# A change to a kernel

A Trainium2 kernel in raw Bass. Each change is traced through the code before it is run; then its result is given, and at the end why.

## The inputs

From the reference program:

~~~python
D_MODEL = 1024
BATCH = 1
SEQ = 512
DEPTH = 1
DEC_BATCH = 1
DEC_SEQ = 64
PAST_LEN = 1024
CHUNK = 64
EPS = 1e-6
WINDOW = 128
A_HEADS = 8
A_KV_HEADS = 2
A_HEAD_DIM = 64
A_GROUP = A_HEADS // A_KV_HEADS
A_WIDTH = A_HEADS * A_HEAD_DIM
A_KV_WIDTH = A_KV_HEADS * A_HEAD_DIM
B_HEADS = 4
B_KEY_DIM = 128
B_VAL_DIM = 128
B_KEY_WIDTH = B_HEADS * B_KEY_DIM
B_WIDTH = B_HEADS * B_VAL_DIM
MIX_WIDTH = A_WIDTH + B_WIDTH
N_IN = A_WIDTH + 2 * A_KV_WIDTH + 2 * B_KEY_WIDTH + 2 * B_WIDTH
N_GROUPS = 4
EXPERTS_PER_GROUP = 4
N_EXPERTS = N_GROUPS * EXPERTS_PER_GROUP
TOP_K = 2
D_EXPERT = 256
kernel_name = "hybrid_swa_sink_hgrn2_hmoe_stream_step"
_drawn_inputs = setup_inputs
def setup_inputs(seed: int = 0) -> dict:
    key = jax.random.key(seed)
    ks = jax.random.split(key, 24)
    f32 = jnp.float32
    w_hist = min(WINDOW, PAST_LEN)
    nrm = lambda k, shape, scale: jax.random.normal(k, shape, f32) * scale
    return {
        "x_prompt": nrm(ks[0], (BATCH, SEQ, D_MODEL), 1.0),
        "x_sample": nrm(ks[1], (DEC_BATCH, DEC_SEQ, D_MODEL), 1.0),
        "cache_k": nrm(ks[2], (DEPTH, DEC_BATCH, w_hist, A_KV_HEADS, A_HEAD_DIM), 1.0),
        "cache_v": nrm(ks[3], (DEPTH, DEC_BATCH, w_hist, A_KV_HEADS, A_HEAD_DIM), 1.0),
        "state_hgrn": nrm(ks[4], (DEPTH, DEC_BATCH, B_HEADS, B_KEY_DIM, B_VAL_DIM), 0.5),
        "norm1_g": 1.0 + nrm(ks[5], (DEPTH, D_MODEL), 0.05),
        "w_in": nrm(ks[6], (DEPTH, D_MODEL, N_IN), D_MODEL ** -0.5),
        "attn_sink": nrm(ks[7], (DEPTH, A_HEADS), 0.5),
        "lower_bounds": nrm(ks[8], (DEPTH + 1, B_KEY_WIDTH), 0.1),
        "hgrn_norm_g": 1.0 + nrm(ks[9], (DEPTH, B_WIDTH), 0.05),
        "w_o": nrm(ks[10], (DEPTH, MIX_WIDTH, D_MODEL), MIX_WIDTH ** -0.5),
        "norm2_g": 1.0 + nrm(ks[11], (DEPTH, D_MODEL), 0.05),
        "w_router_group": nrm(ks[12], (DEPTH, D_MODEL, N_GROUPS), D_MODEL ** -0.5),
        "b_router_group": nrm(ks[13], (DEPTH, N_GROUPS), 0.01),
        "w_router_expert": nrm(ks[14], (DEPTH, N_GROUPS, D_MODEL, EXPERTS_PER_GROUP), D_MODEL ** -0.5),
        "b_router_expert": nrm(ks[15], (DEPTH, N_GROUPS, EXPERTS_PER_GROUP), 0.01),
        "w_gate": nrm(ks[16], (DEPTH, N_EXPERTS, D_MODEL, D_EXPERT), D_MODEL ** -0.5),
        "w_up": nrm(ks[17], (DEPTH, N_EXPERTS, D_MODEL, D_EXPERT), D_MODEL ** -0.5),
        "w_down": nrm(ks[18], (DEPTH, N_EXPERTS, D_EXPERT, D_MODEL), D_EXPERT ** -0.5),
        "final_norm_g": 1.0 + nrm(ks[19], (D_MODEL,), 0.05),
    }
def setup_inputs(seed=0):
    import zlib
    import numpy as np
    out = dict(_drawn_inputs(seed))
    spreads = {}
    factors = {'attn_sink': 5.756, 'b_router_group': 4.888, 'b_router_expert': 8.0}
    for name, (base, spread) in spreads.items():
        noise = np.random.default_rng([zlib.crc32(name.encode()), seed]).standard_normal(out[name].shape)
        drawn = base * np.exp(spread * noise) if base else spread * noise
        out[name] = __import__('jax').numpy.asarray(drawn.astype(out[name].dtype))
    for name, factor in factors.items():
        out[name] = (out[name] * factor).astype(out[name].dtype)
    return out
~~~

## The kernel

This version passes the check below. Parts that the changes do not touch are left out, as marked.

~~~python
from contextlib import ExitStack
import numpy as np
import concourse.bass as bass
from concourse import mybir
ALU = mybir.AluOpType
ACT = mybir.ActivationFunctionType
AX = mybir.AxisListType
F32 = mybir.dt.float32
F32R = mybir.dt.float32r
I32 = mybir.dt.int32
P = 128
D = 1024
KC = D // P
SEQ, DEC = 512, 64
TOK = SEQ + DEC
NT = (TOK + P - 1) // P
PROMPT_TILES = SEQ // P
CHUNK = 64
NCHUNK = TOK // CHUNK
WINDOW = 128
HEADS, KV, HD = 8, 2, 64
GROUP = HEADS // KV
KVW = KV * HD
BH, BK = 4, 128
BW = BH * BK
EPS = 1e-6
NG, EPG = 4, 4
NE = NG * EPG
# ... lines 29 to 32 left out
UNROLL = 4
BLOCKS = NE + MAX_OVER
AHEAD = UNROLL
COLS = (BLOCKS + AHEAD + 1) // 2 * 2
# ... lines 37 to 40 left out
W_GROUPS = [(F0, BW), (K0, 2 * KVW), (Q0, BW), (I0, BW), (QB0, BW), (G0, BW)]
RING = 2
HALF = TOK // 2
EARLY = NCHUNK + 2
def rows_of(t):
    return min(P, TOK - t * P)
def window(c):
    odd = c % 2
    sample = c == NCHUNK - 1
    lo = CHUNK * odd if sample or c >= 2 else P
    hi = P + CHUNK + CHUNK * odd
    start = SEQ if sample else (c - 2) * CHUNK + lo - CHUNK * odd
    return lo, hi, CHUNK * odd, start
# ... lines 54 to 57 left out
def program(nc, io):
    ctx = ExitStack()
    with ctx:
        def sem(name):
            return ctx.enter_context(nc.semaphore(name))
        def sems(name, n):
            return [sem(f"{name}{i}") for i in range(n)]
# ... lines 65 to 70 left out
        ident = place("ident", [P, P])
        ones = place("ones", [P, P])
        earlier = place("earlier", [P, P])
# ... lines 74 to 84 left out
        g2_bc = place("g2_bc", [P, D])
        ng_bc = place("ng_bc", [P, BW])
        w_route = place("w_route", [P, KC, NG + NE])
        b_route = place("b_route", [P, NG + NE])
        sink_bc = place("sink_bc", [P, GROUP])
# ... lines 90 to 93 left out
        small = place("small", [P, 8, 2, GROUP])
        logits = place("logits", [P, NT, NG + NE])
        before = place("before", [P, NT, NE])
# ... lines 97 to 100 left out
        table = place("table", [P, COLS], I32)
        table_tok = place("table_tok", [P, COLS], I32)
        now_tok = place("now_tok", [P, UNROLL, 1], I32)
        now_pair = place("now_pair", [P, UNROLL, 1], I32)
# ... lines 105 to 128 left out
        bias = place("bias", [P, GROUP, WINDOW + CHUNK])
        qbd_at = cursor[0]
        qbd = place("qbd", [P, 2, GROUP, P])
        s_buf = place("s_buf", [P, 2, GROUP, 2 * P])
        pt_at = cursor[0]
        pt = place("pt", [P, 2, 2, GROUP * P])
# ... lines 135 to 140 left out
        x = at("x", [P, NT, D], F32, x_at)
        after_small = x_at + NT * D * 4
# ... lines 143 to 146 left out
        x_first = at("x_first", [P, NT, D], F32, x_first_at)
        w_lo_q = at("w_lo_q", [P, KC, 512], F32R, x_first_at)
        qa = at("qa", [P, GROUP, TOK], F32, gg_at)
        hT_both = at("hT_both", [P, KC, 2 * DEC], F32R, wo_at)
        wo_raw = at("wo_raw", [P, KC, 512], F32, x_at)
        wo_hi = [(wo_hi_top, 2),
                 (at("wo_hi_q", [P, 2, 512], F32R, qbd_at), 2),
                 (at("wo_hi_p", [P, 2, 512], F32R, pt_at + 2 * GROUP * P * 4), 2),
# ... lines 155 to 164 left out
        gf_bc = g2_bc
# ... lines 166 to 172 left out
        junk = kf_flat[:, 0:D]
# ... lines 174 to 186 left out
        xg = place("xg", [P, UNROLL, D])
# ... lines 188 to 193 left out
        y = place("y", [P, 2, D])
        y_end = cursor[0]
        picks = at("picks", [P, NT, 2, NE], F32, kout_at)
        both = at("both", [P, NT, NE], F32, kout_at + NT * 2 * NE * 4)
# ... lines 198 to 220 left out
        we_d = [place(f"we_d{i}", [P, 2, D]) for i in range(UNROLL)]
        gu_hi.append(place("gu_hi1", [P, 2, KC, FE], F32R))
        assert cursor[0] <= nc.sbuf_usable_end
        cursor[0] = after_weights
        pair = place("pair", [P, NT, 2 * D])
        assert cursor[0] <= nc.sbuf_usable_end
# ... lines 227 to 238 stand in the diff
        ssq_ready, rstd_ready, hn_ready, turned, hT_act, hT_dve = (
            sem(n) for n in ("ssq_ready", "rstd_ready", "hn_ready", "turned", "hT_act", "hT_dve"))
        proj_ready, proj_act, proj_dve = (sem(n) for n in ("proj_ready", "proj_act", "proj_dve"))
        f_ready, logf_ready = sem("f_ready"), sem("logf_ready")
        lb_exp, lb_diff = sem("lb_exp"), sem("lb_diff")
        cache_turned, cache_taken, qf_ready, gg_ready = (
            sem(n) for n in ("cache_turned", "cache_taken", "qf_ready", "gg_ready"))
        qbd_ready, scores_ready, scores_taken, negm_ready, exp_done, p_ready = (
            sem(n) for n in ("qbd_ready", "scores_ready", "scores_taken", "negm_ready", "exp_done", "p_ready"))
        p_turned, pt_act, pt_dve, pv_done, o_taken = (
            sem(n) for n in ("p_turned", "pt_act", "pt_dve", "pv_done", "o_taken"))
        kout_turned, kout_ready = sem("kout_turned"), sem("kout_ready")
        half_copied, half_added = sem("half_copied"), sem("half_added")
        v_turned, v_ready = sem("v_turned"), sem("v_ready")
        cum_ready, cum_exp, hops_ready, inner_ready, at_ready, state_ready = (
            sem(n) for n in ("cum_ready", "cum_exp", "hops_ready", "inner_ready", "at_ready", "state_ready"))
        rec_sum, osq_ready, ro_ready, rec_ready, rec_turned, rec_taken = (
            sem(n) for n in ("rec_sum", "osq_ready", "ro_ready", "rec_ready", "rec_turned", "rec_taken"))
        out_ready, x2_ready, ssq2_ready, rstd2_ready, h2_ready = (
            sem(n) for n in ("out_ready", "x2_ready", "ssq2_ready", "rstd2_ready", "h2_ready"))
        h2_stored = sems("h2_stored", NT)
        h2_turned, h2T_act, h2T_dve, logits_ready, logits_taken = (
            sem(n) for n in ("h2_turned", "h2T_act", "h2T_dve", "logits_ready", "logits_taken"))
        route_diff, route_exp, picks_ready, rank_ready, hot_ready, slots_ready = (
            sem(n) for n in ("route_diff", "route_exp", "picks_ready", "rank_ready", "hot_ready", "slots_ready"))
        over_hot_ready, over_slots_ready, over_ready = (
            sem(n) for n in ("over_hot_ready", "over_slots_ready", "over_ready"))
        k_stored, v_stored = sem("k_stored"), sem("v_stored")
        table_ready, steer_ready, xg_clear = sem("table_ready"), sem("steer_ready"), sem("xg_clear")
        expert_in, down_in = sems("expert_in", UNROLL), sems("down_in", UNROLL)
        gathered, stored = sems("gathered", UNROLL), sems("stored", 2)
        col_copied, dma_cleared = sem("col_copied"), sem("dma_cleared")
        x_turned_a, x_turned_b, xT_act, xT_dve, gu_ready, silu_ready, hh_ready = (
            sem(n) for n in ("x_turned_a", "x_turned_b", "xT_act", "xT_dve", "gu_ready", "silu_ready", "hh_ready"))
# ... lines 273 to 279 stand in the diff
        groups = []
        for t in range(NT):
            groups.append(("f", t, "act"))
        groups += [("k", 0, "dve"), ("k", 1, "dve")]
        groups += [("v", 0, "act"), ("v", 1, "act")]
        groups += [("q", i, "act" if i % 2 else "dve") for i in range(2 * GROUP)]
# ... lines 286 to 292 left out
        for n, (_, _, who) in enumerate(groups):
# ... lines 294 to 296 left out
        for n, (kind, _, _) in enumerate(groups):
# ... lines 298 to 317 left out
        def w_raw(k, c):
            raw = w_slot(k)[:, c, 0:w_columns(k)]
            if k < len(W_GROUPS) and W_GROUPS[k][0] == Q0:
                return raw.rearrange("p (b m d) -> p m b d", b=KV, m=GROUP)
# ... lines 322 to 324 left out
        def w_split(k, v):
            if k < len(W_GROUPS) and W_GROUPS[k][0] == Q0:
                return v.rearrange("p (m b d) -> p m b d", b=KV, m=GROUP)
# ... lines 328 to 332 left out
        halved = [n for n, (kind, t, _) in enumerate(groups) if kind in "fig" and t == NT - 1]
# ... lines 334 to 337 left out
        def bank(b, n=512):
# ... lines 339 to 343 left out
        def tok(t):
            return slice(t * P, t * P + rows_of(t))
# ... lines 346 to 348 left out
        def _(sp):
            def store_out(t):
                sp.wait_ge(final_ready, t + 1)
                dst = io["y_p"][tok(t), :] if t < PROMPT_TILES else io["y_s"]
                sp.dma_start(dst, pair[0:rows_of(t), t, 0:D]).then_inc(out_stored, 16)
            def w_group(k):
                if k < len(W_GROUPS):
                    a, n = W_GROUPS[k]
                    sp.dma_start(w_slot(k)[:, :, 0:n],
                                 io["w_in"][:, a:a + n].rearrange("(c p) n -> p c n", p=P)).then_inc(w_in[k], 16)
                else:
                    cols = slice(512 * (k - len(W_GROUPS)), 512 * (k - len(W_GROUPS)) + 512)
                    att = io["w_o"][0:HEADS * HD, cols].rearrange("(b m d) n -> b d m n", b=KV, m=GROUP)
                    for b in range(KV):
                        sp.dma_start(w_slot(k)[b * HD:(b + 1) * HD, 0:GROUP, :], att[b]).then_inc(w_in[k], 16)
                    sp.dma_start(w_slot(k)[:, GROUP:KC, :],
                                 io["w_o"][HEADS * HD:, cols].rearrange("(h p) n -> p h n", p=P)).then_inc(w_in[k], 16)
            for t in range(NT):
                src = io["x_p"][tok(t), :] if t < PROMPT_TILES else io["x_s"]
                sp.dma_start(x_first[0:rows_of(t), t, :], src).then_inc(x_in[t], 16)
                if t == 0:
                    sp.dma_start(g1_bc, io["g1"].partition_broadcast(P)).then_inc(g1_in, 16)
                    for part in range(2):
                        rows = slice(part * KC // 2, (part + 1) * KC // 2)
                        sp.dma_start(w_slot(0)[:, rows, :], io["w_in"][:, F0:F0 + BW].rearrange(
                            "(c p) n -> p c n", p=P)[:, rows, :]).then_inc(w_first[part], 16)
                if t == 1:
                    sp.dma_start(lb_t[:, :], io["lower"].rearrange("a k -> (a k)").partition_broadcast(P)).then_inc(
                        lb_in, 16)
# ... lines 378 to 393 stand in the diff
            sp.dma_start(io["v_win_s"][0:CHUNK, :], io["cache_v"][CHUNK:WINDOW, :]).then_inc(out_stored, 16)
            for k in range(RING, len(W_GROUPS) + 2):
                sp.wait_ge(proj_ready, last_of[min(k - RING, len(W_GROUPS) - 2)] + 1)
                w_group(k)
                if k == 3:
                    sp.wait_ge(v_ready, 2)
                    sp.dma_start(io["v_win_p"], V[:, PROMPT_TILES - 1, :]).then_inc(v_stored, 16)
                    sp.dma_start(io["v_win_s"][CHUNK:WINDOW, :], V[0:DEC, 5, :]).then_inc(v_stored, 16)
            sp.wait_ge(kout_ready, 1)
            sp.dma_start(io["k_win_p"], kout[:, 0, :]).then_inc(k_stored, 16)
            sp.dma_start(io["k_win_s"][CHUNK:WINDOW, :], kout[0:DEC, 1, :]).then_inc(k_stored, 16)
            sp.dma_start(s_sample[:, :].rearrange("k (h v) -> k h v", h=BH),
                         io["state"].rearrange("h k v -> k h v")).then_inc(s_in, 16)
# ... lines 407 to 413 stand in the diff
            def expert_parts(slot, e):
                gate, up = (we_gu[slot][:, i, :, :] for i in range(2))
                for dst, src in ((gate, io["w_gate"]), (up, io["w_up"]), (we_d[slot][:, :, :], io["w_down"])):
                    v = src[bass.ds(e, 1), :, :] if not isinstance(e, int) else src[e:e + 1, :, :]
                    yield dst, v.rearrange("e (p c) n -> p (e c) n", p=P)
            def expert(slot, e, first=0, last=3):
                for part, (dst, src) in list(enumerate(expert_parts(slot, e)))[first:last]:
                    sp.dma_start(dst, src).then_inc(expert_in[slot] if part < 2 else down_in[slot], 16)
# ... lines 422 to 424 left out
            sp.dma_start(io["state_p"].rearrange("h k v -> k h v"),
# ... lines 426 to 428 left out
            sp.dma_start(io["state_s"].rearrange("h k v -> k h v"),
# ... lines 430 to 455 left out
            with sp.If(turns > NE // UNROLL):
                with sp.Fori(0, turns - NE // UNROLL) as i:
                    for slot in range(UNROLL):
                        sp.wait_ge(y_ready, NE - UNROLL + UNROLL * i + slot + 1)
                        e = sp.value_load(steer[0:1, bass.ds(UNROLL * i + slot + 1, 1)], min_val=0, max_val=NE - 1)
                        expert(slot, e)
            for par in range(2):
# ... lines 463 to 469 stand in the diff
        @block.gpsimd
        def _(pool):
            done = [0]
            def chain(ins):
# ... lines 474 to 478 left out
            chain(pool.memset(ident[:, :], 0.0))
            pool.affine_select(out=ident[:, :], in_=ident[:, :], compare_op=ALU.not_equal, fill=1.0, base=0,
                               pattern=[[-1, P]], channel_multiplier=1).then_inc(consts, 1)
            def rstd(which, t, n, scale, waited, signal, src=None, dst=None, rows=P):
                pool.wait_ge(waited, t + 1)
                src = stats[:, which, t:t + 1] if src is None else src
# ... lines 485 to 487 left out
                chain(pool.tensor_scalar(ms[0:rows, at:at + n], src[0:rows], scale, EPS, ALU.mult, ALU.add))
                pool.tensor_tensor(dst[0:rows], ms[0:rows, at:at + n], neghalf[0:rows, 0:n], ALU.pow).then_inc(signal, 1)
            rstd(0, 0, 1, 1.0 / D, ssq_ready, rstd_ready)
# ... lines 491 to 493 left out
            chain(pool.memset(causal[0:CHUNK, CHUNK:P], 0.0))
            chain(pool.memset(decay_m[:, 0, :], 0.0))
            for c in range(2):
                part = decay_m[c * CHUNK:(c + 1) * CHUNK, 0, c * CHUNK:(c + 1) * CHUNK]
                chain(pool.memset(part, 1.0))
                chain(pool.affine_select(out=part, in_=part, compare_op=ALU.is_ge, fill=0.0, base=CHUNK // 2,
                                         pattern=[[0, CHUNK]], channel_multiplier=-1))
# ... lines 501 to 505 left out
            chain(pool.memset(tail_m[CHUNK:P, 0:CHUNK], 0.0))
# ... lines 507 to 510 left out
            for t in range(1, NT):
                rstd(0, t, 1, 1.0 / D, ssq_ready, rstd_ready, rows=rows_of(t))
            base = rt[:, :, :].rearrange("p a b -> p (a b)")[:, 0:WINDOW + CHUNK]
            for b in range(KV):
                chain(pool.iota(base[b * CHUNK:(b + 1) * CHUNK, :], pattern=[[-1, WINDOW + CHUNK]], base=WINDOW,
# ... lines 516 to 519 left out
            for b in range(KV):
                for m in range(GROUP):
                    slope = 2.0 ** (-8.0 * (m + GROUP * b + 1) / HEADS)
                    rows = slice(b * CHUNK, (b + 1) * CHUNK)
                    chain(pool.tensor_scalar(bias[rows, m, :], base[rows, :], -slope, None, ALU.mult))
            pool.sem_inc(bias_ready, 1)
# ... lines 526 to 540 left out
            for c in range(NCHUNK):
                if c >= 2:
                    pool.wait_ge(scores_ready, c - 1)
                for b in range(KV):
                    rows = slice(b * HD, (b + 1) * HD)
                    pool.tensor_copy(qbd[rows, c % 2, :, b * CHUNK:(b + 1) * CHUNK],
                                     qa[rows, :, c * CHUNK:(c + 1) * CHUNK]).then_inc(qbd_ready, 1)
                    pool.wait_ge(qbd_ready, KV * c + b + 1)
            for t in range(NT):
                rstd(0, t, BH, 1.0 / BK, osq_ready, ro_ready, osq[:, :], ro[:, :], rows_of(t))
                if t:
                    rstd(1, t - 1, 1, 1.0 / D, ssq2_ready, rstd2_ready)
            rstd(1, NT - 1, 1, 1.0 / D, ssq2_ready, rstd2_ready, rows=rows_of(NT - 1))
# ... lines 554 to 556 left out
            for par in range(2):
                cols = slice(par * 512, par * 512 + 512)
                pool.dma_start(gf_bc[:, cols], io["gf"][cols].partition_broadcast(P)).then_inc(stored[par], 16)
# ... lines 560 to 563 left out
            def gather(slot, tokens):
                pool.indirect_dma_start(
                    xg[:, slot, :], None, h2_dram, bass.IndirectOffsetOnAxis(ap=tokens, axis=0),
                    bounds_check=TOK - 1, oob_is_err=False).then_inc(gathered[slot], 16)
            def scatter(slot, pairs):
                pool.indirect_dma_start(
                    y_dram, bass.IndirectOffsetOnAxis(ap=pairs, axis=0),
# ... lines 571 to 575 left out
            for s in range(UNROLL):
# ... lines 577 to 580 left out
                scatter(s, table[:, s:s + 1])
            pool.wait_ge(over_ready, 1)
            pool.wait_ge(steer_ready, 1)
            turns = pool.value_load(steer[0:1, 0:1], min_val=NE // UNROLL, max_val=BLOCKS // UNROLL)
            with pool.Fori(1, turns) as i:
                for slot in range(UNROLL):
# ... lines 587 to 600 stand in the diff
        @block.scalar
        def _(act):
            def square_sum(t, which, signal):
                r = rows_of(t)
                if t:
# ... lines 606 to 608 left out
            def h_high(t):
                act.wait_ge(turned, t + 1)
                r = rows_of(t)
                for half in range(2):
                    act.activation(hT_hi[:, 4 * half:4 * half + 4, tok(t)],
# ... lines 614 to 626 left out
            def first_squares(t):
                act.wait_ge(x_in[t], 16)
                square_sum(t, 0, ssq_ready)
            def empty(n):
                kind, t, _ = groups[n]
                act.wait_ge(proj_ready, n + 1)
                b = n % 2
                if n in halved:
                    act.activation(half_home(n), ps[DEC:P, b, :], ACT.Copy).then_inc(half_copied, 1)
                    act.wait_ge(half_added, halved.index(n) + 1)
                    if kind == "i":
                        act.sem_inc(proj_act, 1)
# ... lines 639 to 666 left out
            for n in range(first_filler):
                if groups[n][2] == "act":
                    empty(n)
                kind, index, _ = groups[n]
# ... lines 671 to 687 left out
            def exps(c):
                lo, hi, _, _ = window(c)
# ... lines 690 to 692 left out
                for m in range(GROUP):
# ... lines 694 to 700 left out
            def cum_exps(t):
                r = rows_of(t)
                qin, kin, qex, _, kdec, _ = hgrn_buffers(t)
# ... lines 704 to 712 left out
            def rec_squares(t):
                r = rows_of(t)
                act.wait_ge(rec_sum, t + 1)
                for h in range(BH):
                    cols = slice(h * BK, (h + 1) * BK)
                    last = act.activation(logf[0:r, t, cols], ps[0:r, 5, cols], ACT.Square,
# ... lines 719 to 748 left out
            def mix_high(t):
# ... lines 750 to 753 left out
                act.activation(mix_hi[:, 0:BH, 0:r], mixT[:, 0:BH, tok(t)], ACT.Copy).then_inc(mix_hi_done, 1)
# ... lines 755 to 792 left out
            act.sem_inc(y_act, 2)
# ... lines 794 to 831 left out
            for t in range(NT):
                r = rows_of(t)
                act.wait_ge(sum_ready, 2 * t + 2)
                act.activation(pair[0:r, t, D:2 * D], x[0:r, t, :], ACT.Square,
                               accum_out=stats[0:r, 2, t:t + 1]).then_inc(ssq3_ready, 1)
        @block.vector
        def _(dve):
# ... lines 839 to 850 left out
            def h_low(t):
                r = rows_of(t)
                for half in range(2):
# ... lines 854 to 858 left out
                    last = dve.tensor_tensor(
                        (hT_lo_a, hT_lo_b)[half][:, :, tok(t)],
                        bank(2 + 2 * (t % 3) + half).rearrange("p (c t) -> p c t", c=4)[:, :, 0:r],
                        hT_hi[:, 4 * half:4 * half + 4, tok(t)].bitcast(F32), ALU.subtract)
# ... lines 863 to 869 left out
            dve.wait_ge(g1_in, 16)
# ... lines 871 to 875 left out
            dve.wait_ge(lb_in, 16)
# ... lines 877 to 906 left out
            def empty(n):
                kind, i, _ = groups[n]
# ... lines 909 to 922 left out
            dve.memset(s_buf[:, 1, :, 0:CHUNK], 0.0).then_inc(dve_consts, 1)
# ... lines 924 to 932 left out
                    low(3, 0, KC)
            def softmax_head(c):
                lo, hi, off, _ = window(c)
                par = c % 2
# ... lines 937 to 943 stand in the diff
                dve.wait_ge(scores_taken, c + 1)
                chain(dve.tensor_reduce(small[:, 0, par, :], s_buf[:, par, :, lo:hi], AX.X, ALU.max))
                chain(dve.tensor_tensor(small[:, 0, par, :], small[:, 0, par, :], sink_bc[:, :], ALU.max))
                chain(dve.tensor_scalar(small[:, 1, par, :], small[:, 0, par, :], -1.0, None, ALU.mult))
                dve.tensor_tensor(small[:, 2, par, :], sink_bc[:, :], small[:, 0, par, :],
                                  ALU.subtract).then_inc(negm_ready, 1)
            def softmax_tail(c):
                lo, hi, _, _ = window(c)
# ... lines 952 to 955 left out
                for m in range(GROUP):
# ... lines 957 to 959 left out
            def pt_with(c):
                r = P if c % 2 else CHUNK
# ... lines 962 to 965 left out
            def take_o(c):
                dve.wait_ge(pv_done, c + 1)
                dve.tensor_copy(mixT[:, 0:GROUP, c * CHUNK:(c + 1) * CHUNK],
                                ps[:, 6, 0:GROUP * CHUNK].rearrange("p (m q) -> p m q", m=GROUP)).then_inc(o_taken, 1)
            def gain(t):
# ... lines 971 to 977 stand in the diff
                qin, kin, qex, _, kdec, _ = hgrn_buffers(t)
                nch = r // CHUNK
                dve.wait_ge(cum_exp, 4 * t + 1)
                dve.wait_ge(qf_ready, 1)
                dve.tensor_tensor(qin[:, :, 0:r], qin[:, :, 0:r], qf[:, :, tok(t)], ALU.mult).then_inc(hops_ready, 1)
# ... lines 983 to 987 left out
                chain(dve.tensor_copy(dec[:, :, 0:nch], qex[:, :, CHUNK - 1:r:CHUNK]))
                dve.tensor_tensor(qex[:, :, 0:r], qex[:, :, 0:r], qf[:, :, tok(t)], ALU.mult).then_inc(hops_ready, 1)
                dve.wait_ge(cum_exp, 4 * t + 4)
                dve.tensor_tensor(kdec[0:r, :, :], kdec[0:r, :, :],
                                  kf[0:r, t, :].rearrange("p (h k) -> p h k", h=BH), ALU.mult).then_inc(hops_ready, 1)
            def add_out(t, half):
# ... lines 994 to 1000 stand in the diff
                    chain(last)
                    dve.wait_ge(half_copied, len(halved) + half + 1)
                    last = dve.tensor_tensor(x[0:r, t, cols], x[0:r, t, cols], out_half, ALU.add)
                last.then_inc(x2_ready, 1)
            def inner_and_states(t):
# ... lines 1006 to 1010 left out
                for c in range(r // CHUNK):
# ... lines 1012 to 1014 left out
                    ds = bank(7) if c == 0 else bank(4)
# ... lines 1016 to 1019 left out
                    if n == 0:
                        last = dve.tensor_copy(after[:, :], ds)
                    else:
                        if t == NT - 1:
                            dve.wait_ge(s_in, 16)
                        for h in range(BH):
                            cols = slice(h * BK, (h + 1) * BK)
                            last = dve.scalar_tensor_tensor(after[:, cols], before[:, cols], dec[:, h, c:c + 1],
                                                            ds[:, cols], ALU.mult, ALU.add)
                    last.then_inc(state_ready, 1)
            def normed(t):
# ... lines 1031 to 1036 left out
                for h in range(BH):
                    cols = slice(h * BK, (h + 1) * BK)
                    last = dve.scalar_tensor_tensor(rec[0:r, cols], ps[0:r, 5, cols], ro[0:r, h:h + 1],
                                                    gg[0:r, t, cols], ALU.mult, ALU.mult)
                last.then_inc(rec_ready, 1)
            def make_h2(t):
# ... lines 1043 to 1049 stand in the diff
                dve.scalar_tensor_tensor(h2[0:r, t % 2, :], x[0:r, t, :], stats[0:r, 4, t:t + 1], g2_bc[0:r, :],
                                         ALU.mult, ALU.mult).then_inc(h2_ready, 1)
            def h2T_half(t):
                dve.wait_ge(h2_turned, t + 1)
                dve.tensor_copy(h2T[:, 512:1024], bank(turned_bank(t) + 1)).then_inc(h2T_dve, 1)
            def take_logits(t):
# ... lines 1056 to 1062 stand in the diff
                dve.tensor_tensor(logits[0:r, t, :], ps[0:r, 7, 0:NG + NE], b_route[0:r, :],
                                  ALU.add).then_inc(logits_taken, 1)
            scratch = rt[:, :, :].rearrange("p a b -> p (a b)")
            def pick(t):
                r = rows_of(t)
# ... lines 1068 to 1082 left out
                spread = group_is.unsqueeze(2).to_broadcast([r, NG, EPG])
                places = place_of[:, 4:20].rearrange("p (g e) -> p g e", g=NG)
                for i in range(2):
                    dve.scalar_tensor_tensor(picks[0:r, t, i, :].rearrange("p (g e) -> p g e", g=NG), places, float(i),
                                             spread, ALU.is_equal, ALU.mult)
                chain(dve.scalar_tensor_tensor(both[0:r, t, :].rearrange("p (g e) -> p g e", g=NG), places, 2.0,
# ... lines 1089 to 1094 left out
                else:
                    dve.sem_inc(picks_ready, 1)
# ... lines 1097 to 1140 left out
            def mix_low(t):
# ... lines 1142 to 1147 left out
                dve.tensor_tensor(mix_lo_t[:, 0:BH, :], mixT[:, 0:BH, tok(t)], mix_hi[:, 0:BH, 0:r].bitcast(F32),
# ... lines 1149 to 1198 left out
            dve.tensor_scalar(table[:, 0:NE], ps[:, 5, 0:NE], float(NOWHERE), None, ALU.add).then_inc(table_ready, 1)
# ... lines 1200 to 1204 left out
            chain(dve.tensor_reduce(top_g, logits[:, :, 0:NG], AX.X, ALU.max))
            dve.tensor_tensor(rb[:, :, 0:4], logits[:, :, 0:NG], top_g.unsqueeze(2).to_broadcast([P, NT, 4]), ALU.subtract)
            chosen = compared[:, 0:2 * NT, :].rearrange("p (t i) e -> p t i e", i=2)
            chain(dve.tensor_tensor(chosen, picks[:, :, :, :],
                                    logits[:, :, NG:].unsqueeze(2).to_broadcast([P, NT, 2, NE]), ALU.mult))
# ... lines 1210 to 1268 left out
            def over_table():
# ... lines 1270 to 1272 left out
                dve.tensor_scalar(table[:, NE:COLS], ps[:, 3, 256:256 + OVER_COLS], float(NOWHERE), None,
# ... lines 1274 to 1290 left out
            dve.sem_inc(y_dve, 2)
# ... lines 1292 to 1329 left out
            group_of_blocks(first)
            over_table()
            dve.wait_ge(steer_ready, 1)
            turns = dve.value_load(steer[0:1, 0:1], min_val=NE // UNROLL, max_val=BLOCKS // UNROLL)
            with dve.Fori(1, turns) as i:
# ... lines 1335 to 1342 stand in the diff
            def final(t):
                r = rows_of(t)
                dve.wait_ge(rstd3_ready, t + 1)
                dve.scalar_tensor_tensor(pair[0:r, t, 0:D], x[0:r, t, :], stats[0:r, 5, t:t + 1], gf_bc[0:r, :],
# ... lines 1347 to 1355 stand in the diff
            def turn_x(t):
                r = rows_of(t)
                pe.wait_ge(hn_ready, t + 1)
                if t >= 3:
                    pe.wait_ge(hT_dve, t - 2)
                for c in range(KC):
                    b = 2 + 2 * (t % 3) + c // 4
                    last = pe.transpose(ps[:, b, (c % 4) * P:(c % 4) * P + r], hn[0:r, t % 2, c * P:(c + 1) * P],
                                        ident[0:r, 0:r])
                last.then_inc(turned, 1)
            def project(n):
                kind, i, _ = groups[n]
# ... lines 1368 to 1374 left out
                for c in range(KC):
                    if fresh:
                        pe.wait_ge(w_lo_done, KC * k + c + 1)
                    if kind in "fig":
                        cols = slice(0, 512)
                        h_parts = (hT_hi[:, c, tok(i)], h_lo(c)[:, tok(i)])
                        w_parts = (hi[:, c, cols], lo[:, c, cols])
                        out = ps[0:rows_of(i), b, 0:cols.stop - cols.start]
                        stationary, moving = h_parts, w_parts
                    else:
                        m, half = ("kv".index(kind), i) if kind in "kv" else (i // 2, i % 2)
                        cols, toks = slice(m * P, (m + 1) * P), slice(half * HALF, (half + 1) * HALF)
                        stationary = (hi[:, c, cols], lo[:, c, cols])
# ... lines 1388 to 1393 left out
                        if c == 0:
                            pe.matmul(out, hT_both[:, c, 0:DEC], moving[1], start=False, stop=False)
                        continue
                    pe.matmul(out, stationary[0], moving[0], start=c == 0, stop=False)
# ... lines 1398 to 1405 stand in the diff
                for following in ((1, 2), (3,), (4,), (), ())[t]:
                    turn_x(following)
            pe.wait_ge(ck_in, 16)
            pe.wait_ge(hT_dve, NT)
            pe.transpose(ps[:, 7, 0:P], kout[:, 0, :], ident[:, :]).then_inc(cache_turned, 1)
            for n in range(NT, first_filler):
                project(n)
                if groups[n][:2] == ("q", 0):
                    pe.wait_ge(cache_taken, 1)
                    wait_emptied(pe, "v")
                    for t in range(PROMPT_TILES):
                        pe.transpose(ps[:, 7, t * P:(t + 1) * P], vT[:, tok(t)], ident[:, :])
                    pe.transpose(ps[0:DEC, 6, 0:P], vT[:, tok(NT - 1)], ident[:, :]).then_inc(v_turned, 1)
            def scores(c):
                lo, hi, _, start = window(c)
                pe.wait_ge(qbd_ready, KV * (c + 1))
# ... lines 1422 to 1426 left out
                for m in range(GROUP):
# ... lines 1428 to 1430 left out
            def turn_p(c):
# ... lines 1432 to 1438 left out
                r = P if c % 2 else CHUNK
                for m in range(GROUP):
                    if has_before(c):
                        pe.transpose(ps[:, 4, m * P:(m + 1) * P], s_buf[:, c % 2, m, 0:P], ident[:, :])
                    last = pe.transpose(ps[0:r, 5, m * P:(m + 1) * P], s_buf[:, c % 2, m, P:P + r], ident[:, :])
                last.then_inc(p_turned, 1)
            def attend(c):
                slot_a, slot_b = v_slots(c)
                rows_a = slice(CHUNK, P) if c % 2 else slice(0, P)
                rows_b = slice(0, P if c % 2 else CHUNK)
                if c == 0:
                    pe.wait_ge(v_ready, 2)
                if c == NCHUNK - 1:
                    pe.wait_ge(cv_in, 16)
# ... lines 1453 to 1457 left out
                def probs(part, rows, b):
                    return pt[rows, c % 2, part, :].rearrange("p (m b q) -> p m b q", m=GROUP, b=KV)[:, :, b, :]
                if has_before(c):
                    for b in range(KV):
                        pe.matmul(ps[b * HD:(b + 1) * HD, 6, 0:GROUP * CHUNK], V[rows_a, slot_a, b * HD:(b + 1) * HD],
                                  probs(0, rows_a, b), start=True, stop=False)
                for b in range(KV):
                    last = pe.matmul(ps[b * HD:(b + 1) * HD, 6, 0:GROUP * CHUNK],
# ... lines 1466 to 1468 left out
            def decays(t):
# ... lines 1470 to 1474 left out
                for h in range(BH):
                    cols = slice(h * BK, (h + 1) * BK)
                    pe.matmul(ps[:, 2 + h // 2, (h % 2) * 2 * P:(h % 2 + 1) * 2 * P], logf[0:r, t, cols],
                              decay_m[0:r, :, :], start=True, stop=True)
                    pe.transpose(ps[:, 4, h * P:h * P + r], kf[0:r, t, cols], ident[0:r, 0:r])
                pe.matmul(ps[0:r, 5, :], tail_m[0:r, 0:r], logf[0:r, t, :], start=True, stop=True).then_inc(cum_ready, 1)
            def inner(t):
                r = rows_of(t)
                qin, kin, _, _, kdec, _ = hgrn_buffers(t)
# ... lines 1484 to 1490 left out
                for h in range(BH):
                    cols = slice(h * BK, (h + 1) * BK)
                    for c in range(r // CHUNK):
                        rows = slice(c * CHUNK, (c + 1) * CHUNK)
                        last = pe.matmul(ps[:, 4 if c else 7, cols], kdec[rows, h, :], vf[rows, t, cols],
                                         start=True, stop=True)
                last.then_inc(inner_ready, 1)
            def sums(t):
                r = rows_of(t)
                _, _, qex, aT, _, _ = hgrn_buffers(t)
                pe.wait_ge(at_ready, t + 1)
                if t == NT - 1:
                    pe.wait_ge(s_in, 16)
                elif r > CHUNK:
                    pe.wait_ge(state_ready, 2 * t + 1)
                for h in range(BH):
                    cols = slice(h * BK, (h + 1) * BK)
                    terms = []
                    for c in range(r // CHUNK):
# ... lines 1510 to 1512 left out
                    pe.matmul(ps[0:r, 5, cols], aT[0:r, h, 0:r], vf[0:r, t, cols], start=True, stop=True)
                    for c, before in terms:
                        rows = slice(c * CHUNK, (c + 1) * CHUNK)
                        last = pe.matmul(ps[rows, 5, cols], qex[:, h, rows], before[:, cols], start=False,
                                         stop=True, skip_group_check=True)
                last.then_inc(rec_sum, 1)
            def turn_rec(t):
# ... lines 1520 to 1522 left out
                for h in range(BH):
                    last = pe.transpose(ps[:, 6, h * P:h * P + r], rec[0:r, h * BK:(h + 1) * BK], ident[0:r, 0:r])
                last.then_inc(rec_turned, 1)
            for s, fill in enumerate(slots):
                if s == EARLY:
                    pe.wait_ge(o_taken, NCHUNK)
                    pe.transpose(ps[:, 6, 0:P], kT[:, SEQ - P:SEQ], ident[:, :])
                    pe.transpose(ps[0:DEC, 6, P:2 * P], kT[:, SEQ + WINDOW:], ident[:, :]).then_inc(kout_turned, 1)
# ... lines 1531 to 1571 left out
            def turn_h2(t):
                r = rows_of(t)
                pe.wait_ge(h2_ready, t + 1)
                for c in range(KC):
                    last = pe.transpose(ps[:, turned_bank(t) + c // 4, (c % 4) * P:(c % 4) * P + r],
                                        h2[0:r, t % 2, c * P:(c + 1) * P], ident[0:r, 0:r])
                last.then_inc(h2_turned, 1)
            def route(t):
# ... lines 1580 to 1585 left out
                for c in range(KC):
                    last = pe.matmul(ps[0:r, 7, 0:NG + NE], h2T[:, c * P:c * P + r], w_route[:, c, :],
# ... lines 1588 to 1625 left out
                rank_own(t)
            route(NT - 2)
            out_part(NT - 1, 10, 2 * KC)
            for t in range(NT - 2):
                slots_of(t)
# ... lines 1631 to 1646 stand in the diff
                    last = pe.transpose(ps[:, 1 + half, (c % 4) * P:(c % 4 + 1) * P], xg[:, slot, c:D:KC], ident[:, :])
                last.then_inc(signal, 1)
            def over_slots():
                pe.wait_ge(over_hot_ready, 1)
                for k in range(2 * NT):
# ... lines 1652 to 1655 left out
            def down(i, slot):
                pe.wait_ge(hhT_ready, UNROLL * i + slot + 1)
                pe.wait_ge(y_act, UNROLL * i + slot + 1)
                pe.wait_ge(y_dve, UNROLL * i + slot + 1)
                pe.wait_ge(down_in[slot], 16 * (i + 1))
                for half in range(2):
                    for f in range(2):
# ... lines 1663 to 1668 stand in the diff
            def group_of_blocks(i):
                for slot in range(UNROLL):
                    s = UNROLL * i + slot
                    following = (slot + 1) % UNROLL
                    gu_h, gu_l = gu_hi[slot % 2], gu_lo[slot]
# ... lines 1674 to 1688 left out
                    for f in range(2):
                        last = pe.transpose(ps[:, 3, f * P:(f + 1) * P], hh[:, f:FE:2], ident[:, :])
# ... lines 1691 to 1701 left out
def kernel(**inputs):
# ... lines 1703 to 1707 left out
    layout = {
        "x_p": ("x_prompt", (SEQ, D)), "x_s": ("x_sample", (DEC, D)),
        "cache_k": ("cache_k", (WINDOW, KVW)), "cache_v": ("cache_v", (WINDOW, KVW)),
        "state": ("state_hgrn", (BH, BK, BK)), "g1": ("norm1_g", (D,)), "w_in": ("w_in", (D, G0 + BW)),
        "sink": ("attn_sink", (HEADS,)), "lower": ("lower_bounds", (2, BW)), "ng": ("hgrn_norm_g", (BW,)),
        "w_o": ("w_o", (D, D)), "g2": ("norm2_g", (D,)), "w_rg": ("w_router_group", (D, NG)),
        "b_rg": ("b_router_group", (NG,)), "w_re": ("w_router_expert", (NG, D, EPG)),
        "b_re": ("b_router_expert", (NG, EPG)), "w_gate": ("w_gate", (NE, D, FE)), "w_up": ("w_up", (NE, D, FE)),
        "w_down": ("w_down", (NE, FE, D)), "gf": ("final_norm_g", (D,)),
    }
    results = {
        "y_p": ((SEQ, D), (1, SEQ, D)), "y_s": ((DEC, D), (1, DEC, D)),
        "k_win_p": ((WINDOW, KVW), (1, 1, WINDOW, KV, HD)), "v_win_p": ((WINDOW, KVW), (1, 1, WINDOW, KV, HD)),
        "state_p": ((BH, BK, BK), (1, 1, BH, BK, BK)),
        "k_win_s": ((WINDOW, KVW), (1, 1, WINDOW, KV, HD)), "v_win_s": ((WINDOW, KVW), (1, 1, WINDOW, KV, HD)),
        "state_s": ((BH, BK, BK), (1, 1, BH, BK, BK)),
    }
    arrays, io = {}, {}
    for name, (key, shape) in layout.items():
        arrays[f"in_{name}"] = _np.ascontiguousarray(inputs[key]).reshape(shape)
        io[name] = nc.dram_tensor(f"in_{name}", shape, _mybir.dt.float32, kind="ExternalInput").ap()
    for name, (shape, _) in results.items():
        io[name] = nc.dram_tensor(f"out_{name}", shape, _mybir.dt.float32, kind="ExternalOutput").ap()
    program(nc, io)
    r = _run(nc, [arrays], core_ids=[0])
    return tuple(r.results[0][f"out_{name}"].reshape(shape) for name, (_, shape) in results.items())
~~~

## The check

Each version is built for the chip and then run in the instruction-level simulator with its race detector on. The run must end, and the outputs must be finite and agree with the reference within bounds. A version can fail by a data race, a semaphore race, a deadlock, NaN or inf, wrong values, a read of memory that it has not written, or a refusal by the build. The simulator fills memory that was never written with NaN and refuses most reads of bytes that still belong to an earlier tile.

## Change 1, to the kernel above

~~~diff
--- before.py
+++ after.py
@@ -227,12 +227,13 @@
         ps = ctx.enter_context(nc.psum_tensor("ps", [P, 8, 512], F32))
         h2_dram = nc.dram_tensor("h2_rows", (TOK, D), F32, kind="Internal").ap()
         y_dram = nc.dram_tensor("y_pairs", (PAIRS, D), F32, kind="Internal").ap()
-        x_in, x_again = sems("x_in", NT), sems("x_again", NT)
+        x_in = sems("x_in", NT)
         w_first = sems("w_first", 2)
         mix_hi_done = sem("mix_hi_done")
         w_hi_done, w_lo_done = sem("w_hi_done"), sem("w_lo_done")
-        g1_in, lb_in, ng_in, sink_in, route_in = (sem(n) for n in ("g1_in", "lb_in", "ng_in", "sink_in", "route_in"))
-        g2_in, ck_in, cv_in, s_in = (sem(n) for n in ("g2_in", "ck_in", "cv_in", "s_in"))
+        g1_in, lb_in, ck_in, cv_in, s_in = (sem(n) for n in ("g1_in", "lb_in", "ck_in", "cv_in", "s_in"))
+        small_in = sem("small_in")
+        ALL_SMALL = 16 * (KV + 2 + 1 + NG + 2)
         w_in = sems("w_in", len(W_GROUPS) + 2)
         consts, bias_ready = sem("consts"), sem("bias_ready")
         dve_chain, pool_chain, dve_consts = sem("dve_chain"), sem("pool_chain"), sem("dve_consts")
@@ -273,7 +274,7 @@
         hh_turned, hhT_ready, y_ready, y_act, y_dve = (
             sem(n) for n in ("hh_turned", "hhT_ready", "y_ready", "y_act", "y_dve"))
         gu_hi_done, gu_lo_done, gates_ready = sem("gu_hi_done"), sem("gu_lo_done"), sem("gates_ready")
-        pair_in = sems("pair_in", NT)
+        pair_in = [sems(f"pair_in{i}_", NT) for i in range(2)]
         sum_ready, ssq3_ready, rstd3_ready, final_ready = (
             sem(n) for n in ("sum_ready", "ssq3_ready", "rstd3_ready", "final_ready"))
         out_stored = sem("out_stored")
@@ -378,16 +379,16 @@
             w_group(1)
             for b in range(KV):
                 sp.dma_start(sink_bc[b * CHUNK:(b + 1) * CHUNK, :],
-                              io["sink"][b * GROUP:(b + 1) * GROUP].partition_broadcast(CHUNK)).then_inc(sink_in, 16)
-            sp.dma_start(ng_bc[:, :], io["ng"].partition_broadcast(P)).then_inc(ng_in, 16)
-            sp.dma_start(g2_bc[:, :], io["g2"].partition_broadcast(P)).then_inc(g2_in, 16)
-            sp.dma_start(w_route[:, :, 0:NG], io["w_rg"].rearrange("(c p) g -> p c g", p=P)).then_inc(route_in, 16)
+                              io["sink"][b * GROUP:(b + 1) * GROUP].partition_broadcast(CHUNK)).then_inc(small_in, 16)
+            sp.dma_start(ng_bc[:, :], io["ng"].partition_broadcast(P)).then_inc(small_in, 16)
+            sp.dma_start(g2_bc[:, :], io["g2"].partition_broadcast(P)).then_inc(small_in, 16)
+            sp.dma_start(w_route[:, :, 0:NG], io["w_rg"].rearrange("(c p) g -> p c g", p=P)).then_inc(small_in, 16)
             for g in range(NG):
                 sp.dma_start(w_route[:, :, NG + g * EPG:NG + (g + 1) * EPG],
-                              io["w_re"][g].rearrange("(c p) e -> p c e", p=P)).then_inc(route_in, 16)
-            sp.dma_start(b_route[:, 0:NG], io["b_rg"].partition_broadcast(P)).then_inc(route_in, 16)
+                              io["w_re"][g].rearrange("(c p) e -> p c e", p=P)).then_inc(small_in, 16)
+            sp.dma_start(b_route[:, 0:NG], io["b_rg"].partition_broadcast(P)).then_inc(small_in, 16)
             sp.dma_start(b_route[:, NG:NG + NE], io["b_re"].rearrange("g e -> (g e)").partition_broadcast(P)).then_inc(
-                route_in, 16)
+                small_in, 16)
             sp.dma_start(kout[:, 0, :], io["cache_k"]).then_inc(ck_in, 16)
             sp.dma_start(V[:, 4, :], io["cache_v"]).then_inc(cv_in, 16)
             sp.dma_start(io["k_win_s"][0:CHUNK, :], io["cache_k"][CHUNK:WINDOW, :]).then_inc(out_stored, 16)
@@ -407,7 +408,7 @@
             for t in range(NT):
                 src = io["x_p"][tok(t), :] if t < PROMPT_TILES else io["x_s"]
                 sp.wait_ge(w_lo_done, KC * (len(W_GROUPS) + 1) + min(2 * t + 2, KC))
-                sp.dma_start(x[0:rows_of(t), t, :], src).then_inc(x_again[t], 16)
+                sp.dma_start(x[0:rows_of(t), t, :], src).then_inc(x_in[t], 16)
             def store_h2(t):
                 sp.wait_ge(h2_ready, t + 1)
                 sp.dma_start(h2_dram[tok(t), :], h2[0:rows_of(t), t % 2, :]).then_inc(h2_stored[t], 16)
@@ -463,7 +464,9 @@
                 sp.wait_ge(stored[par], 8 * UNROLL * turns + 16)
             pairs = y_dram.rearrange("(t a) d -> t (a d)", a=2)
             for t in range(NT):
-                sp.dma_start(pair[0:rows_of(t), t, :], pairs[tok(t), :]).then_inc(pair_in[t], 16)
+                for i in range(2):
+                    cols = slice(i * D, (i + 1) * D)
+                    sp.dma_start(pair[0:rows_of(t), t, cols], pairs[tok(t), cols]).then_inc(pair_in[i][t], 16)
             for t in range(NT):
                 store_out(t)
             sp.wait_ge(out_stored, 16 * (4 + NT))
@@ -587,14 +590,12 @@
                     s = UNROLL * i + slot
                     pool.wait_ge(x_turned_b, s + 1)
                     pool.tensor_copy(now_tok[:, slot, :], table_tok[:, bass.ds(s + AHEAD, 1)]).then_inc(col_copied, 1)
-                    pool.wait_ge(col_copied, 2 * s - 2 * UNROLL + 1)
+                    pool.tensor_copy(now_pair[:, slot, :], table[:, bass.ds(s, 1)]).then_inc(col_copied, 1)
+                    pool.wait_ge(col_copied, 2 * s - 2 * UNROLL + 2)
                     pool.sem_inc(dma_cleared, 1)
                     gather(slot, now_tok[:, slot, :])
-                    pool.tensor_copy(now_pair[:, slot, :], table[:, bass.ds(s, 1)]).then_inc(col_copied, 1)
-                    pool.wait_ge(col_copied, 2 * s - 2 * UNROLL + 2)
                     pool.wait_ge(y_act, s + 3)
                     pool.wait_ge(y_dve, s + 3)
-                    pool.sem_inc(dma_cleared, 1)
                     scatter(slot, now_pair[:, slot, :])
             for t in range(NT):
                 rstd(2, t, 1, 1.0 / D, ssq3_ready, rstd3_ready, rows=rows_of(t))
@@ -937,7 +938,7 @@
                 dve.wait_ge(scores_ready, c + 1)
                 if c == 0:
                     dve.wait_ge(bias_ready, 1)
-                    dve.wait_ge(sink_in, 32)
+                    dve.wait_ge(small_in, ALL_SMALL)
                 dve.tensor_tensor(s_buf[:, par, :, lo:hi],
                                   ps[:, 2:4, :].rearrange("p b (m k) -> p (b m) k", m=2)[:, :, lo:hi],
                                   bias[:, :, lo - off:hi - off], ALU.add).then_inc(scores_taken, 1)
@@ -971,7 +972,7 @@
                 r = rows_of(t)
                 dve.wait_ge(proj_act, emptied[groups.index(("g", t, "act"))][1])
                 if t == 0:
-                    dve.wait_ge(ng_in, 16)
+                    dve.wait_ge(small_in, ALL_SMALL)
                 dve.tensor_tensor(gg[0:r, t, :], gg[0:r, t, :], ng_bc[0:r, :], ALU.mult).then_inc(gg_ready, 1)
             def operands(t):
                 r = rows_of(t)
@@ -994,7 +995,7 @@
                 r = rows_of(t)
                 dve.wait_ge(out_ready, 2 * t + half + 1)
                 if half == 0:
-                    dve.wait_ge(x_again[t], 16)
+                    dve.wait_ge(x_in[t], 32)
                 cols = slice(512 * half, 512 * half + 512)
                 last = dve.tensor_tensor(x[0:r, t, cols], x[0:r, t, cols], ps[0:r, half, :], ALU.add)
                 if t == NT - 1:
@@ -1043,7 +1044,7 @@
                 r = rows_of(t)
                 dve.wait_ge(rstd2_ready, t + 1)
                 if t == 0:
-                    dve.wait_ge(g2_in, 16)
+                    dve.wait_ge(small_in, ALL_SMALL)
                 if t >= 2:
                     dve.wait_ge(h2_stored[t - 2], 16)
                     dve.wait_ge(h2_turned, t - 1)
@@ -1056,7 +1057,7 @@
                 r = rows_of(t)
                 dve.wait_ge(logits_ready, t + 1)
                 if t == 0:
-                    dve.wait_ge(route_in, 16 * (3 + NG))
+                    dve.wait_ge(small_in, ALL_SMALL)
                     dve.wait_ge(consts, 2)
                     dve.wait_ge(k_stored, 32)
                     dve.memset(picks[rows_of(NT - 1):P, NT - 1, :, :], 0.0)
@@ -1335,8 +1336,8 @@
                 group_of_blocks(i)
             def weigh(t):
                 r = rows_of(t)
-                dve.wait_ge(pair_in[t], 16)
                 for i in range(2):
+                    dve.wait_ge(pair_in[i][t], 16)
                     dve.scalar_tensor_tensor(x[0:r, t, :], pair[0:r, t, i * D:(i + 1) * D], gates[0:r, i, t:t + 1],
                                              x[0:r, t, :], ALU.mult, ALU.add).then_inc(sum_ready, 1)
                     dve.wait_ge(sum_ready, 2 * t + i + 1)
@@ -1347,9 +1348,11 @@
                                          ALU.mult, ALU.mult).then_inc(final_ready, 1)
             dve.wait_ge(gates_ready, 1)
             weigh(0)
-            for t in range(1, NT):
+            weigh(1)
+            for t in range(2, NT):
                 weigh(t)
-                final(t - 1)
+                final(t - 2)
+            final(NT - 2)
             final(NT - 1)
         @block.tensor
         def _(pe):
@@ -1398,8 +1401,13 @@
                     pe.matmul(out, stationary[0], moving[1], start=False, stop=False)
                     last = pe.matmul(out, stationary[1], moving[0], start=False, stop=c == KC - 1)
                 last.then_inc(proj_ready, 1)
+            def stay_busy(n):
+                for _ in range(n):
+                    pe.matmul(ps[:, 7, 0:P], ident[:, :], ident[:, :], start=True, stop=True)
             pe.wait_ge(consts, 1)
+            stay_busy(13)
             turn_x(0)
+            stay_busy(8)
             for t in range(NT):
                 pe.wait_ge(hT_dve, t + 1)
                 project(t)
@@ -1631,16 +1639,20 @@
             pe.wait_ge(picks_ready, NT - 1)
             rank_before(NT - 2)
             rank_own(NT - 2)
+            stay_busy(10)
             turn_h2(NT - 1)
+            stay_busy(2)
             route(NT - 1)
             slots_of(NT - 2)
             rank_before(NT - 1)
+            stay_busy(5)
             pe.wait_ge(picks_ready, NT)
             rank_own(NT - 1)
             last_rows = rows_of(NT - 1)
             pe.matmul(rank_cols(NT), ones[:, :], before[:, NT - 1, :], start=True, stop=False)
             pe.matmul(rank_cols(NT), ones[0:last_rows, :], both[0:last_rows, NT - 1, :], start=False,
                       stop=True).then_inc(rank_ready, 1)
+            stay_busy(3)
             slots_of(NT - 1)
             def turn_half(slot, half, signal):
                 for c in range(4 * half, 4 * half + 4):
@@ -1663,6 +1675,7 @@
                         last = pe.matmul(bank(4 + 2 * (slot % 2) + half), hhT[:, slot % 2, f, :],
                                          we_d[slot][:, f, 512 * half:512 * half + 512], start=f == 0, stop=f == 1)
                 last.then_inc(y_ready, 1)
+            stay_busy(14)
             pe.wait_ge(gathered[0], 16)
             turn_half(0, 0, x_turned_a)
             turn_half(0, 1, x_turned_b)
~~~

### Trace

1. The hunks, in order.
- H1: `x_again` is dropped; `ng_in`, `sink_in`, `route_in`, `g2_in` become one `small_in`; new constant `ALL_SMALL`.
- H2: `pair_in` becomes 2 × NT semaphores.
- H3: the loads of `sink_bc`, `ng_bc`, `g2_bc`, `w_route`, `b_route` increment `small_in`.
- H4: the reload of `x` increments `x_in[t]`.
- H5: each `pair` load splits into two column halves.
- H6: Pool loop: the `now_pair` copy moves ahead of the gather; one `col_copied` wait and one `dma_cleared` increment go.
- H7, H8, H10, H11: four DVE waits become `small_in >= ALL_SMALL`.
- H9: `add_out` waits `x_in[t] >= 32`.
- H12: `weigh` waits per half.
- H13: `final(t)` lags `weigh` by two.
- H14: `stay_busy` writes `ps[:, 7, 0:P]`, 13 times before and 8 times after `turn_x(0)`.
- H15: `stay_busy` 10, 2, 5, 3 around `turn_h2`, `route`, `rank_*`, `slots_of`.
- H16: `stay_busy(14)` before the first `turn_half`.

2. H1, H3: does `ALL_SMALL` match the DMA count? The DMAs on `small_in` are sink 2, ng 1, g2 1, `w_rg` 1, `w_re` 4, `b_rg` 1, `b_re` 1, which is 11. The constant is 16 × (2 + 2 + 1 + 4 + 2) = 16 × 11 = 176. The old `route_in` wait was 16 × (3 + 4), seven DMAs; 7 + 2 + 1 + 1 = 11 agrees. The Trainium skill, DMA: Bandwidth & Descriptors, warns that DMAs in flight on one semaphore can fill a partial count early. All four printed waits ask for the full 176, which needs every increment. In the printed lines no wait stands before these DMAs on the sync queue, so no cycle forms.

3. A remaining use of a removed name would stop the build. The printed `route` omits lines 1580 to 1585, where TensorE's guard for `w_route` would stand; they are left out, and the diff does not touch them. No printed line keeps an old name.

4. H4, H9: can `x_in[t]` be met by the wrong increment? ScalarE waits `x_in[t] >= 16` in `first_squares`; the second DMA must not count towards it. That DMA is issued behind `sp.wait_ge(w_lo_done, KC * 7 + min(2t + 2, 8))`: 58 for t = 0, 62 for t = 2, 64 for t = 4. Before that, the sync queue passes `sp.wait_ge(proj_ready, ...)` in the weight loop and `sp.wait_ge(kout_ready, 1)`. TensorE reaches `kout_turned` only after `pe.wait_ge(hT_dve, NT)`, which follows every `turn_x(t)`, which waits `hn_ready`; `rstd` waits `ssq_ready`, raised after `act.wait_ge(x_in[t], 16)`. The links from `rstd_ready` to `hn_ready` and from `kout_turned` to `kout_ready` are in omitted lines. On the printed chain the 16 is consumed first, and 32 means both loads have landed.

5. H2, H5, H12: `pairs` has rows of 2D = 2048 floats; half i is columns 1024i to 1024i + 1024, contiguous runs of 4 KiB. Each half has its own semaphore, one DMA, wait 16, placed directly before the read of `pair[0:r, t, i*D:(i+1)*D]`. ScalarE writes `pair[0:r, t, D:2D]` after `sum_ready >= 2t + 2`, so after the read of half 1. Semaphore count: −5 (`x_again`), −4, +1, +5 gives three fewer.

6. H13: the order is weigh 0, 1, 2, final 0, weigh 3, final 1, weigh 4, final 2, final 3, final 4. `final_ready` rises in order of t, as `store_out` expects. `final(t)` needs `rstd3_ready >= t + 1`, from `ssq3_ready`, from `sum_ready >= 2t + 2`, already issued. Its write to `pair[.., t, 0:D]` follows `dve.wait_ge(sum_ready, 2t + 1)`.

7. H6: first trip i = 1, slot 0, s = 4: two copies raise `col_copied` to 2 and the wait is 8 − 8 + 2 = 2. For s = 9: twelve increments, wait 18 − 8 + 2 = 12. Each later s adds two to both sides, so the last trip matches too, and both index columns are complete before the gather and scatter. No printed line waits on `dma_cleared`.

8. H6: does the `now_pair` copy overwrite indices an earlier scatter still reads? In either version the copy stands ahead of the `y_act` and `y_dve` waits of its own s; it loses only `col_copied`, a `sem_inc` and the gather in front of it. The previous reader of `now_pair[:, slot, :]` is the scatter of s − 4. After it Pool passed `pool.wait_ge(y_act, s + 2)` at block s − 1. `y` has two slots, but the lines tying `y_act` to `stored` are left out. That wait is still ahead of the copy, so the move gives up no semaphore order against the scatter.

9. H14: bank 7 is `2 + 2 * (t % 3) + c // 4` for t = 2, c ≥ 4. `ident` is complete at `consts >= 1`. fp32 operands in SBUF and 128 columns into PSUM are legal. No other engine touches bank 7 until `turned >= 3`, raised by a later TensorE instruction. The Trainium skill, TensorE: Matmul & The Clock Gate, states that matmuls start and end in program order, so `turn_x(2)` lands after the fillers, and readers wait on it.

10. H15: in this phase bank 7 holds the router logits. `route` writes `ps[0:r, 7, 0:NG + NE]`, columns 0 to 20, inside the fillers' 0 to 128; DVE reads them in `take_logits`. Is each filler ordered after that read?
- `stay_busy(10)` follows `pe.wait_ge(picks_ready, NT - 1)`; `pick(3)` works from the logits that `take_logits(3)` copied out, so this one is covered. `stay_busy(2)` inherits that wait.
- `stay_busy(5)` follows `route(4)`, `slots_of(3)`, `rank_before(4)` and stands before `pe.wait_ge(picks_ready, NT)`. `route(4)` signals `logits_ready` = 5; DVE then reads `ps[0:64, 7, 0:20]`. The wait that proves `pick(4)` done comes one line after the fillers. `slots_of(3)` concerns tile 3. `rank_before(4)` stands before the `picks_ready, NT` wait in the passing code, with `rank_own(4)` after it. The bodies of both are left out; no printed line orders the five writes after `logits_taken` = 5.

11. Following it through: TensorE's write of `ps[:, 7, 0:128]` and DVE's read of `ps[0:64, 7, 0:20]` share bytes with no semaphore between them in either direction. The Trainium skill, PSUM — Partial Sum Buffer, states that two engines on one bank and quadrant collide, with wrong read data. If the filler ran first, the last tile's logits would be identity values, but the unordered pair exists on every schedule.

12. `stay_busy(3)` and H16's `stay_busy(14)` follow `picks_ready >= 5`, so the logits read is done. `down` uses `4 + 2 * (slot % 2) + half`, bank 7 for slot 1, later on TensorE with `start=f == 0`. Whether `rank_cols` or `slots_of` outputs lie in bank 7 is in omitted lines; the printed table reads use banks 5 and 3.

13. Weighing: the semaphore merges close on full counts (steps 2, 4, 5), and the reorderings keep their waits. The index overwrite in step 8 is at most a possibility resting on omitted lines, and comes later in the run. The write of `stay_busy(5)` against `take_logits(4)` is unordered in the printed code and is met first. The forecast is a data race on PSUM bank 7; wrong routing of the last tile would only show afterwards.

Verdict before the run: it fails with a data race (chance of passing: 17 in 100).

### Result

The version failed with a data race.

~~~text
PsumBankConflict: PSUM bank conflict (core 0): DVE READ(ps) and the earlier PE WRITE(ps) both use PSUM bank 7, partitions 0-31, and nothing orders them: the earlier instruction is PE instruction #1527 and engine DVE is only synchronized with PE instructions through #1519.
Prior Instruction I-4466 :  PE Matmult out=[dt.float32@ps_set+3584:[[4096, 128], [1, 128]]] in=[dt.float32@ident_49_set:[[128, 128], [1, 128]], dt.float32@ident_49_set:[[128, 128], [1, 128]]] start_tensor_calc=True stop_tensor_calc=True tile_size=(128, 128) tile_position=(0, 0) 
Current Instruction I-2235 : DVE TensorTensor wait:S[logits_ready]>=5 out=[dt.float32@logits_73_set+80:[[100, 64], [1, 20]]] in=[dt.float32@ps_set+3584:[[4096, 64], [1, 20]], dt.float32@b_route_66_set:[[20, 64], [1, 20]]] op=AluOpType.add  update:S[logits_taken]++1
~~~

## Trying a fix

Steps 10 and 11 found this: PE `Matmult` #1527 is a filler of `stay_busy(5)`, and the DVE read waiting `logits_ready` >= 5 is `take_logits(4)`, synchronized only through #1519. TensorE needs `logits_taken` >= NT before those fillers; that keeps them ahead of the `picks_ready` wait.

~~~diff
--- before.py
+++ after.py
@@ -1646,4 +1646,5 @@
             slots_of(NT - 2)
             rank_before(NT - 1)
+            pe.wait_ge(logits_taken, NT)
             stay_busy(5)
             pe.wait_ge(picks_ready, NT)
~~~

`take_logits` raises `logits_taken` once per tile, so a count of 5 comes only after the last read of bank 7. `route(NT - 1)` is already issued, and DVE had to reach the same read before `picks_ready` = 5 in the passing kernel, so a deadlock is unlikely. The remaining risk is a later fault that this stop hid: unseen users of bank 7 beside `stay_busy(3)` or `stay_busy(14)`, or the dropped `dma_cleared` increment in the Pool loop. A pass is more likely. Chance of passing: 77 in 100.

The patched version passed the check.

The run confirms that the five fillers of `stay_busy(5)` may stay in bank 7 once TensorE waits for `logits_taken`; the patched version was not run on a chip. The patch cures the fault and gives up only the overlap of these fillers with the last logits read. The forecast's "the last read of bank 7" is false: `down` writes bank 7 for slots 1 and 3 later, so this is the last router-logits read. The forecast's argument against a deadlock rests on the left-out lines that call `take_logits` and `pick`; the pass settles it for this kernel.

## Why change 1 failed

The rule comes from the Trainium skill, PSUM — Partial Sum Buffer: two engines on one bank and quadrant need a semaphore between them. Before the change no filler stood between `route(NT - 1)` and `pe.wait_ge(picks_ready, NT)`. On a chip, overlap raises a collision with wrong read data, and a filler landing first with `start=True` replaces the logits by identity values.

The trace in hindsight. Steps 10 and 11 decided it and hold. The counts recompute: 176; 58, 62, 64; three semaphores fewer; 2 and 12.

Step 10 rested on the omitted bodies of `slots_of` and `rank_before`; the message settles that neither orders the filler after the read. Step 3's doubt closes, since the kernel built and ran. Steps 4, 8, 9 and 12 leaned on omitted lines. Step 8 is false for the first trip of the loop in one point: for s = 4 to 7 the scatter of s − 4 reads `table`, so `now_pair` has no earlier reader there. Its conclusion is not affected. The patched version keeps every filler in bank 7, `stay_busy(3)` and `stay_busy(14)` included, and keeps the Pool loop as the change left it, with one `dma_cleared` increment. Its pass shows that neither these fillers nor the index copy of step 8 fails this check, and that the merged semaphores and the lagged `final` pass beside them. No run tested one of these hunks alone.

To carry over. When filler matmuls are added to keep TensorE busy, check each call site for a result in the target bank that another engine has still to read. A filler that runs on all 128 rows, as here, and whose operands are complete and, like `ident` here, are not written again is safe where every access by another engine to the bank and quadrants that it writes is ordered before it or after it, and where it destroys no result or open sum there that is still needed.
